# A change to a kernel

A Trainium2 kernel in Tile. Each change is traced through the code before it is run; then its result is given, and at the end why.

## The inputs

From the reference program:

~~~python
D_MODEL = 1024
BATCH = 1
SEQ = 2048
DEPTH = 1
GRID_W = 64
CTX_LEN = 256
D_MIX = D_MODEL
D_CONV = D_MIX // 2
CONV_W = 3
D_MLSTM = D_MIX - D_CONV
N_HEADS = 4
HEAD_DIM = D_MLSTM // N_HEADS
CHUNK = 128
N_EXPERTS = 16
CAPACITY_FACTOR = 2
D_EXPERT = 1408
N_MOD = 6
EPS = 1e-6
D_PROJ = 3 * D_CONV + 4 * D_MLSTM + 4 * N_HEADS
kernel_name = "hybrid_conv_mlstm_ecmoe_dit"
_drawn_inputs = setup_inputs
def setup_inputs(seed: int = 0) -> dict:
    key = jax.random.key(seed)
    ks = jax.random.split(key, 24)
    def nrm(k, shape, s):
        return jax.random.normal(k, shape, jnp.float32) * s
    d = D_MODEL
    gate_b = jnp.stack([nrm(ks[10], (DEPTH, N_HEADS), 0.1),
                        3.0 + 3.0 * jax.random.uniform(ks[11], (DEPTH, N_HEADS), jnp.float32),
                        nrm(ks[12], (DEPTH, N_HEADS), 0.1),
                        3.0 + 3.0 * jax.random.uniform(ks[13], (DEPTH, N_HEADS), jnp.float32)], axis=1)
    return {
        "x": nrm(ks[0], (BATCH, SEQ, d), 1.0),
        "c": nrm(ks[1], (BATCH, d), 1.0),
        "ctx": nrm(ks[2], (BATCH, CTX_LEN, d), 1.0),
        "c_ctx": nrm(ks[3], (d,), 1.0),
        "w_mod": nrm(ks[4], (DEPTH, d, N_MOD * d), 0.5 * d ** -0.5),
        "b_mod": nrm(ks[5], (DEPTH, N_MOD * d), 0.01),
        "g_norm1": 1.0 + nrm(ks[6], (DEPTH, d), 0.02),
        "g_norm2": 1.0 + nrm(ks[7], (DEPTH, d), 0.02),
        "w_in": nrm(ks[8], (DEPTH, d, D_PROJ), d ** -0.5),
        "w_out": nrm(ks[9], (DEPTH, D_MIX, d), D_MIX ** -0.5),
        "conv_w": nrm(ks[14], (DEPTH, CONV_W, D_CONV), CONV_W ** -0.5),
        "conv_b": nrm(ks[15], (DEPTH, D_CONV), 0.01),
        "gate_b": gate_b,
        "g_head": 1.0 + nrm(ks[16], (DEPTH, N_HEADS, HEAD_DIM), 0.02),
        "w_router": nrm(ks[17], (DEPTH, d, N_EXPERTS), d ** -0.5),
        "w_gate_e": nrm(ks[18], (DEPTH, N_EXPERTS, d, D_EXPERT), d ** -0.5),
        "w_up_e": nrm(ks[19], (DEPTH, N_EXPERTS, d, D_EXPERT), d ** -0.5),
        "w_down_e": nrm(ks[20], (DEPTH, N_EXPERTS, D_EXPERT, d), D_EXPERT ** -0.5),
        "g_final": 1.0 + nrm(ks[21], (d,), 0.02),
    }
def setup_inputs(seed=0):
    import zlib
    import numpy as np
    out = dict(_drawn_inputs(seed))
    spreads = {}
    factors = {'ctx': 23.16,
     'c_ctx': 26.624,
     'b_mod': 3.801,
     'g_norm1': 4.785,
     'g_norm2': 8.0,
     'conv_b': 64.0,
     'g_head': 64.0,
     'g_final': 7.401}
    for name, (base, spread) in spreads.items():
        noise = np.random.default_rng([zlib.crc32(name.encode()), seed]).standard_normal(out[name].shape)
        drawn = base * np.exp(spread * noise) if base else spread * noise
        out[name] = __import__('jax').numpy.asarray(drawn.astype(out[name].dtype))
    for name, factor in factors.items():
        out[name] = (out[name] * factor).astype(out[name].dtype)
    return out
~~~

## The kernel

This version passes the check below. Parts that the changes do not touch are left out, as marked.

~~~python
from contextlib import ExitStack
import concourse.bass as bass
import concourse.tile as tile
from concourse import mybir
from concourse._compat import with_exitstack
from concourse.masks import make_identity
F32 = mybir.dt.float32
F32R = mybir.dt.float32r
BF16 = mybir.dt.bfloat16
I32 = mybir.dt.int32
AF = mybir.ActivationFunctionType
ALU = mybir.AluOpType
AX = mybir.AxisListType
PSUM = bass.MemoryType.PSUM
DRAM = bass.MemoryType.DRAM
P = 128
D = 1024
KD = D // P
SEQ = 2048
NCTX = 256
NH = 4
NE = 16
CAP = 2 * SEQ // NE
DF = 1408
NFT = DF // P
EPS = 1e-6
ROW = 64
NCH = SEQ // P
XW = D + NE
NDV = 4
QO, KO, TO, VO, CO, SO, YO, PKW = 0, 512, 1024, 1536, 2052, 2568, 3080, 3592
@with_exitstack
def kernel_body(ctx, tc, x, c, cx, c_ctx, w_mod, b_mod, g_norm1, g_norm2, w_in, w_out, conv_w, conv_b,
                       gate_b, g_head, w_router, w_gate_e, w_up_e, w_down_e, g_final, out):
    nc = tc.nc
    V, S, G, T = nc.vector, nc.scalar, nc.gpsimd, nc.tensor
# ... lines 37 to 42 left out
    con = ctx.enter_context(tc.tile_pool(name="con", bufs=1))
    tiny = ctx.enter_context(tc.tile_pool(name="tiny", bufs=2))
    wrawp = ctx.enter_context(tc.tile_pool(name="wrawp", bufs=2))
    whip = ctx.enter_context(tc.tile_pool(name="whip", bufs=3))
    dram = ctx.enter_context(tc.tile_pool(name="dram", bufs=1, space=DRAM))
    PK = [dram.tile([P, SO], F32, name=f"PK{i}") for i in range(NCH)]
    PG = [dram.tile([P, PKW - SO], F32, name=f"PG{i}") for i in range(NCH)]
    MR = dram.tile([2, NCH, NH * P], F32, name="MR")
    XN = dram.tile([SEQ, XW], F32, name="XN")
    ACC = dram.tile([SEQ, D], F32, name="ACC")
    ident = con.tile([P, P], F32, name="ident")
    make_identity(nc, ident)
    ones = con.tile([P, P], F32, name="ones")
    V.memset(ones, 1.0)
    Tf = con.tile([P, P], F32, name="Tf")
    G.affine_select(out=Tf, in_=ones, pattern=[[1, P]], compare_op=ALU.is_ge, fill=0.0, base=0, channel_multiplier=-1)
    Tb = con.tile([P, P], F32, name="Tb")
    G.affine_select(out=Tb, in_=ones, pattern=[[-1, P]], compare_op=ALU.is_ge, fill=0.0, base=0, channel_multiplier=1)
    nhalf = con.tile([P, 1], F32, name="nhalf")
    V.memset(nhalf, -0.5)
    sg = con.tile([P, 2 * P], F32, name="sg")
    tbs = con.tile([P, 5, 8], F32, name="tbs")
    stp = con.tile([P, 5, 8], F32, name="stp")
    rowc = con.tile([P, 8], F32, name="rowc")
    def rsqrt(dst, src, scale, n):
        w = tiny.tile([P, n], F32, name="rs_w", tag=f"rs_w{n}")
        G.tensor_scalar(w, src, scale, EPS, op0=ALU.mult, op1=ALU.add)
        G.tensor_tensor(dst, w, nhalf.to_broadcast([P, n]), op=ALU.pow)
    def load_w(src, rows, cols):
        raw = wrawp.tile([P, rows, cols], F32, name="wraw", tag="wraw")
        nc.sync.dma_start(raw, src)
        return raw
    def split_w(raw, rows, cols, after=None):
        hi = whip.tile([P, rows, cols], F32R, name="whi", tag="whi")
        if after is not None:
            S.activation(hi[:, 0, 0:1], after, AF.Copy)
        S.activation(hi, raw, AF.Copy)
        lo = whip.tile([P, rows, cols], F32R, name="wlo", tag="wlo")
        V.tensor_sub(lo, raw, hi.bitcast(F32))
        return hi, lo
    vcol = con.tile([P, 96], F32, name="vcol")
    lc = con.tile([P, KD, 2], F32, name="lc")
    A1 = con.tile([P, KD, 2], F32, name="A1")
    B1 = con.tile([P, KD, 2], F32, name="B1")
    A2 = con.tile([P, KD], F32, name="A2")
    B2 = con.tile([P, KD], F32, name="B2")
    e1B = con.tile([P, NCH, NH], F32, name="e1B")
    wtB = con.tile([P, NCH, NH], F32, name="wtB")
    wra = con.tile([P, KD, NE], F32, name="wra")
    lgc = con.tile([P, NE], F32, name="lgc")
    ml2b = con.tile([P, D], F32, name="ml2b")
    ml5b = con.tile([P, D], F32, name="ml5b")
    def mod_row_bcast(psp, wk, row, q, evac):
        raw = load_w(w_mod[:, row * D + q * 256:row * D + (q + 1) * 256].rearrange("(k p) n -> p k n", p=P), KD, 256)
        acc = wk.tile([P, 256], F32, name="macc", bufs=2)
        V.tensor_scalar(acc, raw[:, 0, :], lc[:, 0, 0:1], None, op0=ALU.mult)
        for k in range(1, KD):
            V.scalar_tensor_tensor(acc, raw[:, k, :], lc[:, k, 0:1], acc, op0=ALU.mult, op1=ALU.add)
        evac(acc)
    UA = con.tile([P, 2, NCH, NH], F32, name="UA")
    BA = con.tile([P, 2, NCH, NH], F32, name="BA")
    WI = con.tile([P, 2, NCH, NH], F32, name="WI")
    FL = con.tile([P, 2, NCH, NH], F32, name="FL")
    UMB = con.tile([P, NCH, NH], F32, name="UMB")
    BLB = con.tile([P, NCH, NH], F32, name="BLB")
    CMB = con.tile([16, 4, P], F32, name="CMB")
    MB = con.tile([P, NCH + 1, NH], F32, name="MB")
    Cb0 = con.tile([P, NH, P + 1], F32, name="Cb0")
    gbb = con.tile([P, 16], F32, name="gbb")
    nc.gpsimd.dma_start(gbb, gate_b.rearrange("o a b -> o (a b)").broadcast_to([P, 16]))
    ghb = con.tile([P, 512], F32, name="ghb")
    nc.gpsimd.dma_start(ghb, g_head.rearrange("o a b -> o (a b)").broadcast_to([P, 512]))
    left, right = ExitStack(), ExitStack()
    def pool(st, name, bufs, **kw):
        return st.enter_context(tc.tile_pool(name=name, bufs=bufs, reuse_waits="tile", **kw))
    if True:
# ... lines 119 to 124 left out
        def prep_x(src, nt, xts=None):
            ssq = tiny.tile([P, 4], F32, name="ssq")
            rst = tiny.tile([P, 4], F32, name="rst")
            if xts is None:
                xts = []
                for t in range(nt):
                    xt = wk.tile([P, D], F32, name="xt", bufs=4)
                    nc.sync.dma_start(xt, src[t * P:(t + 1) * P, :])
                    xts.append(xt)
            for t, xt in enumerate(xts):
                xq = wk.tile([P, D], BF16, name="xq", bufs=1)
# ... lines 136 to 139 left out
        def prep_k(xn, k, s, h, st):
# ... lines 141 to 143 left out
            pt = ptr.tile([P, 512], F32, name="pt", tag="tr")
            for t in range(nt):
                T.transpose(pt[:, t * P:(t + 1) * P], xn[t][:, k * P:(k + 1) * P], ident)
            if ntok == 512 or k % 2 == 0:
                st[0] = hp.tile([P, 512], F32R, name="hhi", tag="hhi")
                st[1] = hp.tile([P, 512], F32R, name="hlo", tag="hlo")
# ... lines 150 to 153 left out
            hf = wl.tile([P, 512], F32, name="hf", bufs=2)
# ... lines 155 to 159 left out
        def prep(src, ntok, s):
            h, st = ([], []), [None, None]
            xn = prep_x(src, ntok // P)
            for k in range(KD):
                prep_k(xn, k, s, h, st)
            return h
        wms = []
        for q in range(4):
            for r in range(2):
                if q == 0:
                    m = (wk.tile([P, KD, 256], F32, name="wm", tag="KT", bufs=1) if r else
                         wrawp.tile([P, KD, 256], F32, name="wm", tag="wraw"))
                else:
                    m = whip.tile([P, KD, 256], F32, name="wm", tag="wlo" if r else "whi")
                wms.append(m)
        vrow = wk.tile([72, P], F32, name="vrow", tag="wkk", bufs=1)
# ... lines 176 to 179 left out
        vrow2 = wk.tile([24, P], F32, name="vrow2", tag="Cst1", bufs=1)
# ... lines 181 to 184 left out
        def wm_load(q):
            for r in range(2):
                o_ = r * D + q * 256
                nc.sync.dma_start(wms[q * 2 + r], w_mod[:, o_:o_ + 256].rearrange("(k p) n -> p k n", p=P))
# ... lines 189 to 194 left out
        for t in range(4):
            xt = wk.tile([P, D], F32, name="xt", bufs=4)
# ... lines 197 to 201 left out
        lcr = wk.tile([16, P], F32, name="lcr", tag="Kt", bufs=2)
        S.activation(lcr, vrow[0:16, :], AF.Silu)
        pv = psm.tile([P, 512], F32, name="pv", tag="sm")
        T.transpose(pv[:, 0:16], lcr, ident[:16, :16])
        V.tensor_copy(lc.rearrange("p k s -> p s k"), pv[:, 0:16].rearrange("p (s k) -> p s k", s=2))
        pv = psm.tile([P, 512], F32, name="pv", tag="sm")
# ... lines 208 to 213 left out
        for q in range(4):
            pmf = psm.tile([P, 512], F32, name="pm", tag="sm")
            pm = pmf[:, 0:8].rearrange("p (r i s) -> p r i s", r=2, i=2)
            for r in range(2):
                pr = pmm.tile([P, 512], F32, name="pr", tag="mm")
                for k in range(KD):
                    T.matmul(pr[:2, :256], lc[:, k, :], wms[q * 2 + r][:, k, :], start=k == 0, stop=k == KD - 1)
                mrow = wk.tile([2, 256], F32, name="mrow", tag="cm" if r else "ur", bufs=1)
# ... lines 222 to 239 left out
        wg = wl.tile([P, KD, 16], F32, name="wg", bufs=1)
        nc.gpsimd.dma_start(wg, w_in[:, 3584:3600].rearrange("(k p) n -> p k n", p=P))
        wgp = wl.tile([P, 2, KD, 32], F32R, name="wgp", bufs=1)
        zr = wl.tile([P, KD, 16], F32, name="zr", bufs=1)
# ... lines 244 to 248 left out
        sel = wl.tile([32, 16], F32, name="sel", bufs=1)
        V.tensor_add(sel, ident[:32, 0:16], ident[:32, 16:32])
        mstate = {}
        def gates(h, nch, blk):
# ... lines 253 to 255 left out
            pg = pmm.tile([P, 512], F32, name="pg", tag="mm")
# ... lines 257 to 259 left out
            gsb = wl.tile([32, 512], F32, name="gsb", tag="hf", bufs=2)
            V.tensor_copy(gsb[:, :ntok], pg[:32, :ntok])
            p2 = psm.tile([P, 512], F32, name="p2", tag="sm")
            for t in range(nch):
                T.matmul(p2[:, t * 16:(t + 1) * 16], gsb[:, t * P:(t + 1) * P], sel, start=True, stop=True)
            Gs = wk.tile([P, 4, 16], F32, name="Gs", bufs=1)
# ... lines 266 to 268 left out
            fv = wk.tile([P, 2, 4, NH], F32, name="fv", bufs=1)
            lf = wk.tile([P, 2, 4, NH], F32, name="lf", bufs=1)
            e = wk.tile([P, 2, 4, NH], F32, name="ge", bufs=1)
# ... lines 272 to 279 left out
            pb = psm.tile([P, 512], F32, name="pb", tag="sm")
# ... lines 281 to 284 left out
            bL = wk.tile([P, 2, 4, NH], F32, name="bL", bufs=1)
            V.tensor_copy(bL[:, :, :nch], pb[:, 2 * nn:4 * nn].rearrange("p (d c h) -> p d c h", d=2, h=NH))
            if blk is None:
                bt = wk.tile([P, 2, 2, NH], F32, name="bt", bufs=1)
                ut = wk.tile([P, 2, 2, NH], F32, name="ut", bufs=1)
# ... lines 290 to 296 left out
            uc = wk.tile([P, 2, 4, NH], F32, name="uc", bufs=1)
            V.tensor_copy(uc[:, :, :nch], ut)
            pu = psm.tile([P, 512], F32, name="pu", tag="sm")
            for d in range(2):
                T.transpose(pu[:nn, d * P:(d + 1) * P], uc[:, d, :nch].rearrange("p c h -> p (c h)"), ident)
            ur = wk.tile([16, 2, P], F32, name="ur", bufs=1)
            V.tensor_copy(ur[:nn], pu[:nn, 0:2 * P].rearrange("p (d t) -> p d t", d=2))
            cm = wk.tile([16, 2, P], F32, name="cm", bufs=1)
            V.tensor_tensor_scan(cm[:nn, 0], ur[:nn, 0], ur[:nn, 0], -3e38, op0=ALU.max, op1=ALU.max)
            V.tensor_tensor_scan(cm[:nn, 1, ::-1], ur[:nn, 1, ::-1], ur[:nn, 1, ::-1], -3e38, op0=ALU.max, op1=ALU.max)
            dg = wk.tile([16, 2, 16], F32, name="dg", bufs=1)
            V.tensor_scalar(dg[:nn, 0, :nn], ident[:nn, :nn], cm[:nn, 0, P - 1:P], None, op0=ALU.mult)
            V.tensor_scalar(dg[:nn, 1, :nn], ident[:nn, :nn], cm[:nn, 1, 0:1], None, op0=ALU.mult)
            pum = psm.tile([P, 512], F32, name="pum", tag="sm")
            for d in range(2):
                T.matmul(pum[:, d * nn:(d + 1) * nn], ones[:nn, :], dg[:nn, d, :nn], start=True, stop=True)
            um = wk.tile([P, 2, 4, NH], F32, name="um", bufs=1)
            V.tensor_copy(um[:, :, :nch], pum[:, :2 * nn].rearrange("p (d c h) -> p d c h", d=2, h=NH))
            res = {}
            def chain(d, mprev, umx, bl):
                Mn = wk.tile([P, 4, NH], F32, name="Mn", bufs=1)
                V.tensor_max(Mn[:, :nch], mprev, umx)
                e1 = wk.tile([P, 4, NH], F32, name=f"e1{d}", bufs=2)
                V.tensor_sub(e1[:, :nch], mprev, Mn[:, :nch])
                S.activation(e1[:, :nch], e1[:, :nch], AF.Exp)
                wt = wk.tile([P, 4, NH], F32, name=f"wt{d}", bufs=2)
                V.tensor_sub(wt[:, :nch], uc[:, d, :nch], Mn[:, :nch])
                S.activation(wt[:, :nch], wt[:, :nch], AF.Exp)
                res[d] = (e1, wt)
            mF = wk.tile([P, 5, NH], F32, name="mF", bufs=2)
# ... lines 327 to 335 left out
            if blk is None:
                mBc = wk.tile([P, 3, NH], F32, name="mBc", bufs=1)
# ... lines 338 to 341 left out
                chain(1, mBc[:, 1:3], um[:, 1, :nch], bL)
                V.tensor_copy(MB[:, NCH], mBc[:, 0])
            else:
                V.tensor_copy(UMB[:, blk * 4:blk * 4 + 4], um[:, 1])
                V.tensor_copy(CMB[:, blk], cm[:, 1])
                mrows(0, blk, mF[:, 0:4], cm[:, 0], wk, psm)
            return res
        def mrows(d, blk, mprev, cmx, wk, psm):
            mp = wk.tile([P, 16], F32, name="mp", bufs=1)
            V.tensor_copy(mp.rearrange("p (c h) -> p c h", h=NH), mprev)
            jk = wk.tile([16, 16], F32, name="jk", bufs=1)
            col = wk.tile([16, 1], F32, name="mcol", bufs=1)
            V.scalar_tensor_tensor(jk, mp[:16], 1.0, ident[:16, :16], op0=ALU.mult, op1=ALU.mult, accum_out=col)
            rm = wk.tile([16, P], F32, name="rm", bufs=2)
            V.tensor_scalar(rm, cmx, col, None, op0=ALU.max)
            nc.scalar.dma_start(MR[d, blk * 4:blk * 4 + 4].rearrange("c (h t) -> (c h) t", h=NH), rm)
            pM = psm.tile([P, 512], F32, name="pM", tag="sm")
            T.transpose(pM[:, :16], rm, ident[:16, :16])
            wi = WI[:, d, blk * 4:blk * 4 + 4].rearrange("p c h -> p (c h)")
            V.tensor_sub(wi, mp, pM[:, :16])
            S.activation(wi, wi, AF.Exp)
            fl = FL[:, d, blk * 4:blk * 4 + 4].rearrange("p c h -> p (c h)")
            V.tensor_tensor(fl, BA[:, d, blk * 4:blk * 4 + 4].rearrange("p c h -> p (c h)"), pM[:, :16], op=ALU.add)
            S.activation(fl, fl, AF.Exp, scale=-1.0)
        def wtile(n0):
            raw = load_w(w_in[:, n0:n0 + 256].rearrange("(k p) n -> p k n", p=P), KD, 256)
            return split_w(raw, KD, 256)
        def wstat(w, i, h, ntok):
            hi, lo = w
            his, los = h
            ps = pmm.tile([P, 512], F32, name="ps", tag="mm")
            for k in range(KD):
                wh = hi[:, k, i * P:(i + 1) * P]
                T.matmul(ps[:, :ntok], wh, his[k], start=k == 0, stop=False)
                T.matmul(ps[:, :ntok], wh, los[k], start=False, stop=False)
                T.matmul(ps[:, :ntok], lo[:, k, i * P:(i + 1) * P], his[k], start=False, stop=k == KD - 1)
            return ps
        def hstat(w, h, t):
            hi, lo = w
            his, los = h
            ps = pmm.tile([P, 512], F32, name="ps", tag="mm")
            for k in range(KD):
                hh = his[k][:, t * P:(t + 1) * P]
                T.matmul(ps[:, :256], hh, hi[:, k, :], start=k == 0, stop=False)
                T.matmul(ps[:, :256], hh, lo[:, k, :], start=False, stop=False)
                T.matmul(ps[:, :256], los[k][:, t * P:(t + 1) * P], hi[:, k, :], start=False, stop=k == KD - 1)
            return ps
        Cst = {}
        def state_update(KT, t, V1, st, d, Kt=None, first=False):
            e1, wt = st
            wkk = wk.tile([P, NH, P], F32, name="wkk", bufs=1)
            V.tensor_tensor(wkk, Kt, wt[:, t].unsqueeze(2).to_broadcast([P, NH, P]), op=ALU.mult)
            if d == 1 and first is False:
                Cn = Cb0
            else:
                Cn = wk.tile([P, NH, P + 1], F32, name=f"Cst{d}", bufs=2 if d == 0 else 1)
            for hp_ in range(2):
                pu = psm.tile([P, 512], F32, name="pU", tag="sm")
                for i in range(2):
                    hh = hp_ * 2 + i
                    T.matmul(pu[:, i * 129:(i + 1) * 129], wkk[:, hh, :], V1[:, hh, :], start=True, stop=True)
                if first:
                    V.tensor_copy(Cn[:, hp_ * 2:hp_ * 2 + 2], pu[:, :258].rearrange("p (h v) -> p h v", h=2))
                else:
                    for i in range(2):
                        hh = hp_ * 2 + i
                        V.scalar_tensor_tensor(Cn[:, hh], Cst[d][:, hh], e1[:, t, hh:hh + 1],
                                               pu[:, i * 129:(i + 1) * 129], op0=ALU.mult, op1=ALU.add)
            Cst[d] = Cn
        def ktok(KT, t):
            pk = ptr.tile([P, 512], F32, name="pk", tag="tr")
            for hh in range(NH):
                T.transpose(pk[:, hh * P:(hh + 1) * P], KT[:, hh, t * P:(t + 1) * P], ident)
            Kt = wk.tile([P, NH, P], F32, name="Kt", bufs=2)
            S.activation(Kt, pk.rearrange("p (h k) -> p h k", h=NH), AF.Copy)
            return Kt
        KTc = wk.tile([P, NH, NCTX], F32, name="KTc", bufs=4, tag="xt")
        V1cc = wk.tile([P, 2, NH, P + 1], F32, name="V1c", bufs=4, tag="xt")
        V1c = [V1cc[:, 0], V1cc[:, 1]]
        for t in range(2):
            V.memset(V1c[t][:, :, P:P + 1], 1.0)
        pl2 = {}
        cbs = [Cb0]
        def loads(ch):
            pk = pl2["w"].tile([P, SO], F32, name="pk", bufs=2)
            nc.sync.dma_start(pk, PK[ch])
            mb = pl2["w"].tile([P, 2, NH, P], F32, name="mb", bufs=2)
            for d in range(2):
                nc.sync.dma_start(mb[:, d].rearrange("p h t -> p (h t)"), MR[d, ch:ch + 1].broadcast_to([P, 512]))
            return pk, mb
        def stage_a(ch, pk, mb):
            Cb = cbs[0]
            qT = pk[:, QO:QO + 512].rearrange("p (h t) -> p h t", h=NH)
            kT = pk[:, KO:KO + 512].rearrange("p (h t) -> p h t", h=NH)
            Kt = pk[:, TO:TO + 512].rearrange("p (h t) -> p h t", h=NH)
            V1 = pk[:, VO:VO + 516].rearrange("p (h t) -> p h t", h=NH)
            Cf = pk[:, CO:CO + 516].rearrange("p (h t) -> p h t", h=NH)
            G.affine_select(out=mb[:, 0], in_=mb[:, 0], pattern=[[0, NH], [1, P]], compare_op=ALU.is_ge, fill=3e38,
                            base=0, channel_multiplier=-1)
            G.affine_select(out=mb[:, 1], in_=mb[:, 1], pattern=[[0, NH], [-1, P]], compare_op=ALU.is_ge, fill=3e38,
                            base=0, channel_multiplier=1)
            for d in range(2):
                for hh in range(NH):
                    S.activation(mb[:, d, hh], mb[:, d, hh], AF.Exp, scale=-1.0, bias=UA[:, d, ch, hh:hh + 1])
            pP = pl2["sm"].tile([P, NH, P], F32, name="pP", tag="sm")
            for hh in range(NH):
                T.matmul(pP[:, hh], kT[:, hh], qT[:, hh], start=True, stop=True)
            for d in range(2):
                V.tensor_tensor(mb[:, d], pP, mb[:, d], op=ALU.mult)
            yield
            num = pl2["w"].tile([P, 2, NH, P + 1], F32, name="num", bufs=2)
            Cd = (Cf, Cb)
            for d in range(2):
                for hp_ in range(2):
                    pa = pl2["ab"].tile([P, 2, P + 1], F32, name="pa", tag="ab")
                    for i in range(2):
                        hh = hp_ * 2 + i
                        T.matmul(pa[:, i], qT[:, hh], Cd[d][:, hh], start=True, stop=True)
                    pb = pl2["ab"].tile([P, 2, P + 1], F32, name="pb", tag="ab")
                    for i in range(2):
                        hh = hp_ * 2 + i
                        T.matmul(pb[:, i], mb[:, d, hh], V1[:, hh], start=True, stop=True)
                        S.activation(num[:, d, hh], pa[:, i], AF.Copy, scale=WI[:, d, ch, hh:hh + 1])
                    V.tensor_tensor(num[:, d, hp_ * 2:hp_ * 2 + 2], num[:, d, hp_ * 2:hp_ * 2 + 2], pb, op=ALU.add)
            den = pl2["w"].tile([P, 2, NH], F32, name="den", bufs=2)
            V.scalar_tensor_tensor(den, num[:, :, :, P], -1.0, num[:, :, :, P], op0=ALU.mult, op1=ALU.max)
            V.tensor_tensor(den, den, FL[:, :, ch], op=ALU.max)
            V.reciprocal(den, den)
            hm = pl2["w"].tile([P, NH, P], F32, name="hm", bufs=2)
            for hh in range(NH):
                V.tensor_scalar(hm[:, hh], num[:, 0, hh, 0:P], den[:, 0, hh:hh + 1], None, op0=ALU.mult)
                V.scalar_tensor_tensor(hm[:, hh], num[:, 1, hh, 0:P], den[:, 1, hh:hh + 1], hm[:, hh],
                                       op0=ALU.mult, op1=ALU.add)
            hs = pl2["w"].tile([P, NH], F32, name="hs", bufs=2)
            for hh in range(NH):
                S.activation(num[:, 0, hh, 0:P], hm[:, hh], AF.Square, accum_out=hs[:, hh:hh + 1])
            hr = pl2["w"].tile([P, NH], F32, name="hr", bufs=2)
            rsqrt(hr, hs, 1.0 / P, NH)
            yield
            if ch > 0:
                wkk = pl2["w"].tile([P, NH, P], F32, name="wkk", bufs=1)
                V.tensor_tensor(wkk, Kt, wtB[:, ch].unsqueeze(2).to_broadcast([P, NH, P]), op=ALU.mult)
                Cn = pl2["w"].tile([P, NH, P + 1], F32, name="Cn", bufs=2)
                for hp_ in range(2):
                    pu = pl2["ab"].tile([P, 2, P + 1], F32, name="pu", tag="ab")
                    for i in range(2):
                        hh = hp_ * 2 + i
                        T.matmul(pu[:, i], wkk[:, hh], V1[:, hh], start=True, stop=True)
                    for i in range(2):
                        hh = hp_ * 2 + i
                        V.scalar_tensor_tensor(Cn[:, hh], Cb[:, hh], e1B[:, ch, hh:hh + 1], pu[:, i],
                                               op0=ALU.mult, op1=ALU.add)
                cbs[0] = Cn
            yield hm, hr, pk
        for blk in range(4):
            KT = wk.tile([P, NH, 512], F32, name="KT", bufs=1)
            for j in range(2):
                w = wtile(2048 + j * 256)
                if blk == 0:
                    for i in range(2):
                        ps = wstat(w, i, hc, NCTX)
                        S.activation(KTc[:, j * 2 + i, :], ps[:, :NCTX], AF.Copy)
                for i in range(2):
                    ps = wstat(w, i, h, 512)
                    S.activation(KT[:, j * 2 + i, :], ps, AF.Copy)
            if blk == 0:
                pv = psm.tile([P, 512], F32, name="pv", tag="sm")
                T.transpose(pv[:, :24], vrow2, ident[:24, :24])
                V.tensor_copy(vcol[:, 72:96], pv[:, :24])
            V1s = [wk.tile([P, NH, P + 1], F32, name="V1", bufs=4) for _ in range(4)]
            for j in range(2):
                w = wtile(2560 + j * 256)
                if blk == 0:
                    for t in range(2):
                        ps = hstat(w, hc, t)
                        V.tensor_copy(V1c[t][:, j * 2:j * 2 + 2, 0:P], ps[:, :256].rearrange("p (h v) -> p h v", h=2))
                for t in range(4):
                    if j == 0:
                        V.memset(V1s[t][:, :, P:P + 1], 1.0)
                    ps = hstat(w, h, t)
                    V.tensor_copy(V1s[t][:, j * 2:j * 2 + 2, 0:P], ps[:, :256].rearrange("p (h v) -> p h v", h=2))
            if blk == 0:
                gc = gates(hc, 2, None)
            gl = gates(h, 4, blk)
            if blk == 0:
                for d in range(2):
                    for n, t in enumerate((0, 1) if d == 0 else (1, 0)):
                        state_update(KTc, t, V1c[t], gc[d], d, Kt=ktok(KTc, t), first=n == 0)
            for j in range(2):
                w = wtile(1536 + j * 256)
                for i in range(2):
                    ps = wstat(w, i, h, 512)
                    qt = wl.tile([P, 512], F32, name="qt", tag="hf", bufs=2)
                    S.activation(qt, ps, AF.Copy, scale=P ** -0.5)
                    for t in range(4):
                        o_ = QO + (j * 2 + i) * P
                        nc.scalar.dma_start(PK[blk * 4 + t][:, o_:o_ + P], qt[:, t * P:(t + 1) * P])
            for t in range(4):
                ch = blk * 4 + t
                st = nc.scalar
                st.dma_start(PK[ch][:, CO:CO + 516], Cst[0].rearrange("p h v -> p (h v)"))
                Kt = ktok(KT, t)
                if ch < NCH - 1:
                    state_update(KT, t, V1s[t], gl[0], 0, Kt=Kt)
                st.dma_start(PK[ch][:, TO:TO + 512], Kt.rearrange("p h k -> p (h k)"))
                st.dma_start(PK[ch][:, VO:VO + 516], V1s[t].rearrange("p h k -> p (h k)"))
                st.dma_start(PK[ch][:, KO:KO + 512].rearrange("p (h t) -> p h t", h=NH), KT[:, :, t * P:(t + 1) * P])
            if blk == 3:
                V.scalar_tensor_tensor(A2, A2, 1.0, vcol[:, 72:80], op0=ALU.add, op1=ALU.mult)
                for hh in range(NH):
                    V.tensor_tensor_scan(MB[:, NCH - 1::-1, hh], UMB[:, ::-1, hh], BLB[:, ::-1, hh], MB[:, NCH, hh:hh + 1],
                                         op0=ALU.max, op1=ALU.add)
                MnB = wk.tile([P, NCH, NH], F32, name="MnB", bufs=1)
# ... lines 555 to 561 left out
                wr = wk.tile([P, KD, NE], F32, name="wr", bufs=1)
                nc.sync.dma_start(wr, w_router[0].rearrange("(k p) e -> p k e", p=P))
                V.tensor_tensor(wra, wr, A2.unsqueeze(2).to_broadcast([P, KD, NE]), op=ALU.mult)
                b2r = wk.tile([P, KD, P], F32, name="b2r", tag="xt", bufs=4)
                V.tensor_copy(b2r, B2.unsqueeze(2).to_broadcast([P, KD, P]))
                pcr = psm.tile([P, 512], F32, name="pcr", tag="sm")
# ... lines 568 to 573 left out
                pl2["sm"] = pool(right, "p2sm", 1, space=PSUM, side="right")
                ahead = [list(stage_a(NCH - 1, *loads(NCH - 1)))[-1]]
            hnext = prep(x[(blk + 1) * 512:(blk + 2) * 512], 512, 0) if blk < 3 else None
            row = blk + 2
            def mod_tile(q, row=row):
                def ev_b(acc, dst=(ml2b if row == 2 else ml5b), q=q):
                    pq = pmm.tile([P, 512], F32, name="pq", tag="mm")
                    bq = wl.tile([1, 256], F32, name="bq", bufs=2)
                    nc.gpsimd.dma_start(bq, b_mod[0:1, row * D + q * 256:row * D + (q + 1) * 256])
                    T.matmul(pq[:, :256], ones, acc, start=True, stop=False)
                    T.matmul(pq[:, :256], ones[0:1, :], bq, start=False, stop=True)
                    S.activation(dst[:, q * 256:(q + 1) * 256], pq[:, :256], AF.Copy)
                def ev_c(acc, dst=(B2 if row == 3 else A2), q=q, v0=(40 if row == 3 else 48)):
                    pq = pmm.tile([P, 512], F32, name="pq", tag="mm")
                    for i in range(2):
                        T.matmul(pq[:, i:i + 1], acc[:, i * P:(i + 1) * P], ones[:, 0:1], start=True, stop=True)
                    V.tensor_tensor(dst[:, q * 2:q * 2 + 2], vcol[:, v0 + q * 2:v0 + q * 2 + 2], pq[:, 0:2], op=ALU.add)
                mod_row_bcast(psm, wl, row, q, ev_b if row in (2, 5) else ev_c)
            for j in range(2):
                mod_tile(j)
                w = wtile(3072 + j * 256)
                for t in range(4):
                    so = wl.tile([P, 256], F32, name="so", bufs=2)
# ... lines 597 to 601 left out
            for j in range(2):
# ... lines 603 to 605 left out
                for i in range(2):
                    ps = wstat(w, i, h, 512)
                    cst = wl.tile([P, 512], F32, name="cs", bufs=2)
# ... lines 609 to 612 left out
                for i in range(2):
# ... lines 614 to 616 left out
                    y = wl.tile([P, 512], F32, name="y", bufs=2)
# ... lines 618 to 636 left out
    if True:
# ... lines 638 to 640 left out
        def loads_b(ch):
            pg = wk.tile([P, PKW - SO], F32, name="pg", bufs=2)
            nc.sync.dma_start(pg, PG[ch])
            xt = wk.tile([P, D], F32, name="xt", bufs=2)
            nc.sync.dma_start(xt, x[ch * P:(ch + 1) * P, :])
            return pg, xt
        def stage_b(ch, hm, hr, pk, pg, xt):
            so = pg[:, :512]
            yc = pg[:, 512:].rearrange("p (h t) -> p h t", h=NH)
            for hh in range(NH):
                V.scalar_tensor_tensor(hm[:, hh], hm[:, hh], hr[:, hh:hh + 1], so[:, hh * P:(hh + 1) * P],
                                       op0=ALU.mult, op1=ALU.mult)
            yh = wk.tile([P, KD, P], F32R, name="yh", bufs=2)
            yl = wk.tile([P, KD, P], F32R, name="yl", bufs=2)
            S.activation(yh[:, 0:4], yc, AF.Copy)
            V.tensor_sub(yl[:, 0:4], yc, yh.bitcast(F32)[:, 0:4])
            pt = ptr.tile([P, NH, P], F32, name="pt", tag="tr")
            for hh in range(NH):
                T.transpose(pt[:, hh], hm[:, hh], ident)
            S.activation(yh[:, 4:8], pt, AF.Copy)
            V.tensor_sub(yl[:, 4:8], pt, yh.bitcast(F32)[:, 4:8])
            x2 = wk.tile([P, D], F32, name="x2", bufs=2)
            for half in range(2):
                po = pop.tile([P, 512], F32, name="po", tag="po")
                if half:
                    yield x2
                wsl = slice(half * 512, (half + 1) * 512)
                for n_, k in enumerate((4, 5, 6, 7, 0, 1, 2, 3)):
                    if half and n_ == 4:
                        yield x2
                    T.matmul(po, yh[:, k], woh[k][:, wsl], start=n_ == 0, stop=False)
                    T.matmul(po, yh[:, k], wol[k][:, wsl], start=False, stop=False)
                    T.matmul(po, yl[:, k], woh[k][:, wsl], start=False, stop=n_ == KD - 1)
                V.tensor_tensor(x2[:, wsl], po, xt[:, wsl], op=ALU.add)
            nc.scalar.dma_start(ACC[ch * P:(ch + 1) * P, :], x2)
            xs = wk.tile([P, XW], F32, name="xs", bufs=3)
            ss = wk.tile([P, 1], F32, name="ss", bufs=2)
            S.activation(xs[:, :D], x2, AF.Square, accum_out=ss)
            sr = wk.tile([P, 1], F32, name="sr", bufs=2)
            rsqrt(sr, ss, 1.0 / D, 1)
            V.tensor_scalar(xs[:, :D], x2, sr, None, op0=ALU.mult)
            yield xs, x2, sr
        def c_half(xT, x2, half):
            pt = ptr.tile([P, NH, P], F32, name="pt", tag="tr")
            for i in range(4):
                k = half * 4 + i
                T.transpose(pt[:, i], x2[:, k * P:(k + 1) * P], ident)
            if half:
                V.tensor_copy(xT[:, 4:8], pt)
            else:
                S.activation(xT[:, 0:4], pt, AF.Copy)
        def stage_c(ch, xs, sr, xT, tail=None):
            pl = ptr.tile([P, 512], F32, name="pl", tag="tr")
            for half in range(2):
                if half and tail is not None:
                    tail()
                for k in range(half * 4, half * 4 + 4):
                    T.matmul(pl[:, :NE], xT[:, k], wra[:, k], start=k == 0, stop=k == KD - 1)
            lg = wk.tile([P, NE], F32, name="lg", bufs=2)
            V.scalar_tensor_tensor(lg, pl[:, :NE], sr, lgc, op0=ALU.mult, op1=ALU.add)
            nm = wk.tile([P, 1], F32, name="nm", bufs=2)
            V.tensor_reduce(nm, lg, axis=AX.X, op=ALU.max, negate=True)
            sm = wk.tile([P, 1], F32, name="sm", bufs=2)
            S.activation(lg, lg, AF.Exp, bias=nm, accum_out=sm)
            V.reciprocal(sm, sm)
            V.tensor_scalar(xs[:, D:XW], lg, sm, None, op0=ALU.mult)
            nc.scalar.dma_start(XN[ch * P:(ch + 1) * P, :], xs)
            return xs
        def stage_d(ch, xs):
            pt = ptr.tile([P, NH, P], F32, name="pt", tag="tr")
            T.transpose(pt[:NE, 0], xs[:, D:XW], ident)
            if ch < 2:
                V.tensor_copy(sg[:NE, ch * P:(ch + 1) * P], pt[:NE, 0])
                return
            at = wk.tile([NE, P], F32, name="at", bufs=2)
            V.tensor_copy(at, pt[:NE, 0])
            nc.scalar.dma_start(sg[(ch // 2) * NE:(ch // 2 + 1) * NE, (ch % 2) * P:(ch % 2 + 1) * P], at)
        tbi = wk.tile([P, 8], I32, name="tbi", bufs=1)
        G.iota(tbi, pattern=[[1, 8]], base=0, channel_multiplier=0)
        q8 = wk.tile([P, 8], F32, name="q8", bufs=1)
        V.tensor_copy(q8, tbi)
        for i in range(5):
            V.tensor_scalar(tbs[:, i], q8, float(8 ** (4 - i)), None, op0=ALU.mult)
            V.memset(stp[:, i], float(8 ** (4 - i)))
        V.memset(rowc[:, 0:NDV + 1], float(SEQ - CAP))
        V.memset(rowc[:, NDV + 1:8], float(SEQ - 2 * CAP))
        bl, slt = Tf, Tb
        dfi = wk.tile([P, P], I32, name="dfi", bufs=1)
        G.iota(dfi, pattern=[[1, P]], base=P, channel_multiplier=-1)
        V.tensor_scalar(dfi, dfi, NE - 1, None, op0=ALU.bitwise_and)
        V.tensor_scalar(bl, dfi, 0.0, None, op0=ALU.is_equal)
        G.affine_select(out=slt, in_=bl, pattern=[[1, P]], compare_op=ALU.is_gt, fill=0.0, base=0, channel_multiplier=-1)
        woh, wol = {}, {}
        for n_, k2 in enumerate((2, 3, 0, 1)):
            raw = load_w(w_out[k2 * 2 * P:(k2 + 1) * 2 * P, :].rearrange("(k p) n -> p k n", p=P), 2, D)
            if n_ < 3:
                hi = whip.tile([P, 2, D], F32R, name="whi", tag="whi")
                lo = whip.tile([P, 2, D], F32R, name="wlo", tag="wlo")
            else:
                hi = wk.tile([P, 2, D], F32R, name="whi3", bufs=1)
                lo = wk.tile([P, 2, D], F32R, name="wlo3", bufs=1)
            V.tensor_mul(raw, raw, ml2b.unsqueeze(1).to_broadcast([P, 2, D]))
            S.activation(hi, raw, AF.Copy)
            V.tensor_sub(lo, raw, hi.bitcast(F32))
            woh[2 * k2], woh[2 * k2 + 1] = hi[:, 0], hi[:, 1]
            wol[2 * k2], wol[2 * k2 + 1] = lo[:, 0], lo[:, 1]
        ra, rb = ahead[0], None
        def new_xT():
            return wk.tile([P, KD, P], F32, name="xT", bufs=1)
        rc = None
        for ch in range(NCH - 2, -1, -1):
            ga = stage_a(ch, *loads(ch))
            next(ga)
            if rc is not None:
                stage_d(ch + 3, rc)
            if rb is not None:
                xT = new_xT()
                c_half(xT, rb[1], 0)
                c_half(xT, rb[1], 1)
            gb = stage_b(ch + 1, *ra, *loads_b(ch + 1))
            next(gb)
            next(ga)
            next(gb)
            nb = next(gb)
            if rb is not None:
                rc = stage_c(ch + 2, rb[0], rb[2], xT)
            ra, rb = next(ga), nb
        gb = stage_b(0, *ra, *loads_b(0))
        next(gb)
        stage_d(2, rc)
        xT = new_xT()
        c_half(xT, rb[1], 0)
        c_half(xT, rb[1], 1)
        x2 = next(gb)
        rc = stage_c(1, rb[0], rb[2], xT)
        xT = new_xT()
        c_half(xT, x2, 0)
        nb = next(gb)
        stage_d(1, rc)
        rc = stage_c(0, nb[0], nb[2], xT, tail=lambda: c_half(xT, x2, 1))
        stage_d(0, rc)
    left.close()
    right.close()
    lst = ctx.enter_context(tc.tile_pool(name="lst", bufs=1, reuse_waits="tile"))
    AH = lst.tile([P, 2, 8, NE], BF16, name="AHi")
    RB = lst.tile([P, NE, 16, 4], BF16, name="RB")
    i128 = lst.tile([P, P], BF16, name="i128")
    with tc.tile_pool(name="rt", bufs=1, reuse_waits="tile") as rt, tc.tile_pool(name="rtp", bufs=2, space=PSUM, reuse_waits="tile") as rtp:
        i128i = rt.tile([P, P], I32, name="i128i")
        G.iota(i128i, pattern=[[1, P]], base=1, channel_multiplier=0)
        G.tensor_copy(i128, i128i)
        jci = rt.tile([P, 2, 8, 2], I32, name="jci")
        G.iota(jci[:, :, :, 0], pattern=[[1, 2], [2, 8]], base=0, channel_multiplier=0)
        G.iota(jci[:, :, :, 1], pattern=[[0, 2], [0, 8]], base=0, channel_multiplier=1)
        jpc = rt.tile([P, 2, 8, 2], BF16, name="jpc")
        G.tensor_copy(jpc, jci)
        cnt = rt.tile([P, 8], F32, name="cnt")
        V.memset(cnt, 0.0)
        jks = [rt.tile([P, 2 * P], BF16, name=f"jk{q}") for q in range(1, 8)]
        js = rt.tile([P, 8], F32, name="js")
        nj = rt.tile([P, 1], F32, name="nj")
        def select(key, first):
            cand = rt.tile([P, 8], F32, name="cand", bufs=3)
            V.tensor_scalar(cand, tbs[:, 0], first - 0.5, None, op0=ALU.add)
            for i in range(5):
                for q in range(1, NDV + 1):
                    V.tensor_scalar(jks[q - 1], key, cand[:, q:q + 1], 0.0, op0=ALU.is_lt, op1=ALU.add,
                                    accum_out=cnt[:, q:q + 1])
                for q in range(NDV + 1, 8):
                    S.activation(jks[q - 1], key, AF.Sign, scale=-1.0, bias=cand[:, q:q + 1], accum_out=cnt[:, q:q + 1])
                ct = rt.tile([P, 8], F32, name="ctb", bufs=2)
                if i < 4:
                    G.tensor_scalar(ct, tbs[:, i + 1], cand[:, 0:1], None, op0=ALU.add)
                else:
                    G.tensor_scalar(ct, cand[:, 0:1].to_broadcast([P, 8]), 0.5, None, op0=ALU.add)
                pn = rtp.tile([P, 512], F32, name="pn", tag="pn")
                T.matmul(pn[:, :8], bl, cnt, start=True, stop=True)
                V.scalar_tensor_tensor(js[:, 1:8], pn[:, 1:8], 1.0, rowc[:, 1:8], op0=ALU.mult, op1=ALU.is_le, accum_out=nj)
                cand = rt.tile([P, 8], F32, name="cand", bufs=3)
                V.scalar_tensor_tensor(cand, stp[:, i], nj, ct, op0=ALU.mult, op1=ALU.add)
            return cand[:, 0:1]
        sgi = sg.bitcast(I32)
        ki = rt.tile([P, 2 * P], I32, name="ki")
        top = rt.tile([P, 2 * P], F32, name="top")
        V.tensor_scalar(ki, sgi, 15, None, op0=ALU.logical_shift_right)
        V.tensor_copy(top, ki)
        kj = rt.tile([P, 2 * P], I32, name="kj")
        V.tensor_scalar(kj, sgi, 32767, None, op0=ALU.bitwise_and)
        low = rt.tile([P, 2 * P], F32, name="low")
        G.tensor_scalar(low, kj, 1.0, None, op0=ALU.add)
        tt = select(top, 0.0)
        key = rt.tile([P, 2 * P], F32, name="key")
        V.tensor_scalar(key, top, tt, 65536.0, op0=ALU.is_gt, op1=ALU.mult)
        V.scalar_tensor_tensor(top, top, tt, low, op0=ALU.is_equal, op1=ALU.mult)
        V.tensor_add(key, key, top)
        kt = select(key, 1.0)
        gt = rt.tile([P, 2 * P], BF16, name="gt")
        V.tensor_scalar(gt, key, kt, None, op0=ALU.is_gt)
        eq = rt.tile([P, 2 * P], BF16, name="eq")
        V.tensor_scalar(eq, key, kt, None, op0=ALU.is_equal)
        sc = rt.tile([P, 2, 2 * P], F32, name="sc")
        zz = rt.tile([P, 2 * P], BF16, name="zz")
        V.memset(zz, 0.0)
        V.tensor_tensor_scan(sc[:, 0], gt, zz, 0.0, op0=ALU.add, op1=ALU.add)
        V.tensor_tensor_scan(sc[:, 1], eq, zz, 0.0, op0=ALU.add, op1=ALU.add)
        pn = rtp.tile([P, 512], F32, name="pn", tag="pn")
        T.matmul(pn[:, 0:1], bl, sc[:, 0, 2 * P - 1:2 * P], start=True, stop=True)
        T.matmul(pn[:, 1:3], slt, sc[:, :, 2 * P - 1], start=True, stop=True)
        off = rt.tile([P, 4], F32, name="off")
        V.tensor_copy(off[:, 0:3], pn[:, 0:3])
        lim = rt.tile([P, 1], F32, name="lim")
        V.tensor_add(lim, off[:, 0:1], off[:, 2:3])
        V.tensor_scalar(lim, lim, -1.0, float(CAP), op0=ALU.mult, op1=ALU.add)
        G.tensor_add(off[:, 3:4], off[:, 1:2], off[:, 2:3])
        V.scalar_tensor_tensor(eq, sc[:, 1], lim, eq, op0=ALU.is_le, op1=ALU.mult)
        V.tensor_add(gt, gt, eq)
# ... lines 857 to 859 left out
        pn = rtp.tile([P, 512], F32, name="pn", tag="pn")
        for i in range(2):
            T.transpose(pn[:, i * P:(i + 1) * P], sc[:, 0, i * P:(i + 1) * P], ident)
        hib = rt.tile([P, 2, 8, NE], BF16, name="hib")
# ... lines 864 to 873 left out
    with tc.tile_pool(name="xw", bufs=2, reuse_waits="tile") as xraw, tc.tile_pool(name="xh", bufs=2, reuse_waits="tile") as xhi, \
            tc.tile_pool(name="ex", bufs=2, reuse_waits="tile") as wk, \
            tc.tile_pool(name="exmm", bufs=3, space=PSUM, reuse_waits="tile") as pmm, \
            tc.tile_pool(name="extr", bufs=1, space=PSUM, reuse_waits="tile") as ptr, \
            tc.tile_pool(name="exac", bufs=4, space=PSUM, reuse_waits="tile") as pac:
        def xprep(e):
            oh = wk.tile([P, 2, 8, P], BF16, name="oh", bufs=1)
# ... lines 881 to 884 left out
            pi = ptr.tile([P, 512], F32, name="pi", tag="tr")
# ... lines 886 to 888 left out
            ic = wk.tile([P, 4], F32, name="ic", bufs=1)
            V.tensor_copy(ic, pi[:, 0:4])
            idx = wk.tile([P, 2], I32, name="idx", bufs=3)
            icv = ic.rearrange("p (h f) -> p f h", f=2)
            V.scalar_tensor_tensor(idx[:, ::-1], icv[:, 0], float(P), icv[:, 1], op0=ALU.mult, op1=ALU.add)
            gxs = [wk.tile([P, XW], F32, name="gx", bufs=2) for _ in range(2)]
# ... lines 895 to 897 left out
            gg = wk.tile([P, 2], F32, name="gg", bufs=2)
            for hf_ in range(2):
                V.tensor_copy(gg[:, hf_:hf_ + 1], gxs[hf_][:, D + e:D + e + 1])
            xh = wk.tile([P, KD, 2 * P], F32R, name="xh", bufs=2)
            xl = wk.tile([P, KD, 2 * P], F32R, name="xl", bufs=2)
            for k2 in range(KD // 2):
                pt = ptr.tile([P, 2, 2 * P], F32, name="ptx", tag="tr")
# ... lines 905 to 908 left out
                for i in range(2):
                    k = k2 * 2 + i
                    S.activation(xh[:, k], pt[:, i], AF.Identity, scale=A2[:, k:k + 1], bias=B2[:, k:k + 1])
                    xf = wk.tile([P, 2 * P], F32, name="xf", bufs=2)
# ... lines 913 to 915 left out
        def wsplit_d(src, rows, gate=None, after=None):
            raw = xraw.tile([P, rows, D], F32, name="draw", tag="draw")
            if gate is not None:
                V.tensor_copy(raw[:, 0, 0:1], gate)
            nc.sync.dma_start(raw, src)
            hi = xhi.tile([P, rows, D], F32R, name="dhi", tag="dhi")
            if after is not None:
                S.activation(hi[:, 0, 0:1], after, AF.Copy)
            S.activation(hi, raw, AF.Copy)
            lo = xhi.tile([P, rows, D], F32R, name="dlo", tag="dlo")
            V.tensor_sub(lo, raw, hi.bitcast(F32))
            return hi, lo
# ... lines 928 to 930 left out
        def rms(a, q):
            fs = wk.tile([P, 1], F32, name="fs", bufs=2)
            S.activation(q, a, AF.Square, accum_out=fs)
            fr = wk.tile([P, 1], F32, name="fr", bufs=2)
            rsqrt(fr, fs, 1.0 / D, 1)
            return fr
        def early(t):
            a = wk.tile([P, D], F32, name="ea", tag="yv" if t % 2 else "ea", bufs=2 if t % 2 else 1)
            nc.sync.dma_start(a, ACC[t * P:(t + 1) * P, :])
            q = wk.tile([P, D], BF16, name="eq", tag="oh", bufs=1)
            fr = rms(a, q)
            V.scalar_tensor_tensor(a, a, fr, gfb, op0=ALU.mult, op1=ALU.mult)
            nc.sync.dma_start(out[t * P:(t + 1) * P, :], a)
# ... lines 944 to 957 left out
        def rows(e, hf_):
            return bass.IndirectOffsetOnAxis(ap=idx_of[e][:, hf_:hf_ + 1], axis=0)
        idx_of = {}
        def finish(e, xp, accs, hfs=(0, 1)):
            gg = xp[2]
            idx_of[e] = xp[3]
            for hf_ in hfs:
                yv = wk.tile([P, D], F32, name="yv", bufs=2)
                if e >= NE - 2:
                    ar = wk.tile([P, XW], F32, name="gx", bufs=2)[:, :D]
# ... lines 968 to 979 left out
                q = wk.tile([P, D], BF16, name="eq", tag="oh", bufs=1)
# ... lines 981 to 986 left out
        for e in range(NE):
# ... lines 988 to 990 left out
            for pr in range(npair):
# ... lines 992 to 1001 left out
                for i in range(n):
                    ps = pmm.tile([P, 2, 2 * P], F32, name="psx", tag="mm")
# ... lines 1004 to 1010 left out
                    sgt = wk.tile([P, 2 * P], F32, name="sgt", bufs=2)
                    S.activation(sgt, ps[:, 0], AF.Silu)
                    V.tensor_tensor(sgt, ps[:, 1], sgt, op=ALU.mult)
                    hh = wk.tile([P, 2 * P], F32R, name="hh", bufs=4)
                    S.activation(hh, sgt, AF.Copy)
                    hl = wk.tile([P, 2 * P], F32R, name="hl", bufs=4)
# ... lines 1017 to 1019 left out
                if pend and not (e == NE - 1 and last):
                    pe, pxp, paccs, ppr, plast = pend.pop()
                    if paccs is None:
                        paccs = [pac.tile([P, 512], F32, name="ac", tag="ac") for _ in range(4)]
# ... lines 1024 to 1043 left out
_INS = ["x", "c", "ctx", "c_ctx", "w_mod", "b_mod", "g_norm1", "g_norm2", "w_in", "w_out", "conv_w", "conv_b",
        "gate_b", "g_head", "w_router", "w_gate_e", "w_up_e", "w_down_e", "g_final"]
_OUTS = [((1, SEQ, D), "float32")]
def kernel(**inputs):
# ... lines 1048 to 1052 left out
    for name in _INS:
        a = _np.ascontiguousarray(inputs[name])
        arrays[f"in_{name}_dram"] = a
        args.append(nc.dram_tensor(f"in_{name}_dram", a.shape, mybir.dt.from_np(a.dtype), kind="ExternalInput").ap())
    for i, (shape, dtype) in enumerate(_OUTS):
        dt = mybir.dt.from_np(_np.dtype(dtype))
        args.append(nc.dram_tensor(f"out_{i}_dram", shape, dt, kind="ExternalOutput").ap())
# ... lines 1060 to 1064 left out
~~~

## The check

Each version is built for the chip and then run in the instruction-level simulator with its race detector on. The run must end, and the outputs must be finite and agree with the reference within bounds. A version can fail by a data race, a semaphore race, a deadlock, NaN or inf, wrong values, a read of memory that it has not written, or a refusal by the build. The simulator fills memory that was never written with NaN and refuses most reads of bytes that still belong to an earlier tile. Tile gives a tile its slot at its first write; tiles of one tag take their slots in the order in which the code first writes them, while other ready work may be reordered; a deadlock over slots is found when the kernel is built.

## Change 1, to the kernel above

~~~diff
--- before.py
+++ after.py
@@ -430,7 +430,6 @@
                 nc.sync.dma_start(mb[:, d].rearrange("p h t -> p (h t)"), MR[d, ch:ch + 1].broadcast_to([P, 512]))
             return pk, mb
         def stage_a(ch, pk, mb):
-            Cb = cbs[0]
             qT = pk[:, QO:QO + 512].rearrange("p (h t) -> p h t", h=NH)
             kT = pk[:, KO:KO + 512].rearrange("p (h t) -> p h t", h=NH)
             Kt = pk[:, TO:TO + 512].rearrange("p (h t) -> p h t", h=NH)
@@ -449,6 +448,7 @@
             for d in range(2):
                 V.tensor_tensor(mb[:, d], pP, mb[:, d], op=ALU.mult)
             yield
+            Cb = cbs[0]
             num = pl2["w"].tile([P, 2, NH, P + 1], F32, name="num", bufs=2)
             Cd = (Cf, Cb)
             for d in range(2):
@@ -748,9 +748,10 @@
         def new_xT():
             return wk.tile([P, KD, P], F32, name="xT", bufs=1)
         rc = None
+        ga = stage_a(NCH - 2, *loads(NCH - 2))
+        next(ga)
         for ch in range(NCH - 2, -1, -1):
-            ga = stage_a(ch, *loads(ch))
-            next(ga)
+            gn = None
             if rc is not None:
                 stage_d(ch + 3, rc)
             if rb is not None:
@@ -761,10 +762,14 @@
             next(gb)
             next(ga)
             next(gb)
+            if ch > 0:
+                gn = stage_a(ch - 1, *loads(ch - 1))
+                next(gn)
             nb = next(gb)
             if rb is not None:
                 rc = stage_c(ch + 2, rb[0], rb[2], xT)
             ra, rb = next(ga), nb
+            ga = gn
         gb = stage_b(0, *ra, *loads_b(0))
         next(gb)
         stage_d(2, rc)
~~~

### Trace

1. Hunks in order.
   - Hunk 1 drops `Cb = cbs[0]` from the head of `stage_a`.
   - Hunk 2 puts it after the first `yield`, before `num`.
   - Hunk 3 creates `ga` for chunk 14 before the loop, runs its first segment, and replaces the loop-head creation by `gn = None`.
   - Hunk 4 creates `gn = stage_a(ch - 1, *loads(ch - 1))` when `ch > 0`, between the second and third `next(gb)`, and ends with `ga = gn`. Tags reached early are `pk` (2 slots), `mb` (2 slots) and `pP` (tag `sm`, 1 slot); DRAM reads are `PK` and `MR`.

2. Does the first segment use `Cb`? It holds the five views of `pk`, the two `affine_select` calls, the `Exp` activations, the `pP` matmuls on `kT` and `qT`, and the products into `mb`. None names `Cb`. Its first use is `Cd = (Cf, Cb)`, after the new binding. The third segment reads the same generator-local name in `scalar_tensor_tensor(Cn[:, hh], Cb[:, hh], ...)`, so every read follows the binding.

3. Which state does each chunk see? Chunk 15 was exhausted by `list(stage_a(...))`, bound `Cb0` and left `cbs[0] = Cn(15)`. In trip ch=14, `next(ga)` runs segment 2 and binds Cn(15). The early segment 1 of chunk 13 binds nothing. Then `ra, rb = next(ga), nb` runs segment 3 of chunk 14 and stores Cn(14). Trip 13 binds Cn(14) in its segment 2. In a middle trip, ch=7, Cn(8) is bound, as the recurrence needs. With the old binding line, an early start would have captured Cn(9) for chunk 7; the moved line prevents exactly that.

4. Yield counts. `stage_a` yields three times: one `next` before or late in the previous trip, then two in its own trip. The value taken into `ra` is therefore `hm, hr, pk`. `stage_b` yields at the start of half 1, at `n_ == 4`, and at the end; the third gives `xs, x2, sr`. That count is unchanged. At ch=0, `gn` stays None, `ra = next(ga)` still uses the live generator of chunk 0, and the None in `ga` is never advanced afterwards.

5. Can `pk` starve? At trip 14, `loads(13)` is traced while pk(14) still has segment 3 readers (`Kt`, `V1`) to come. Two slots exist: pk(15) and pk(14). The new tile takes the slot of pk(15), whose last reads, `wkk` and the `pu` matmuls, were traced in `ahead`. At ch=7, pk(6) replaces pk(8), whose segment 3 closed in the previous trip. `stage_b` accepts `pk` but its body never reads it. Every release needed lies earlier in the code, so no cycle forms.

6. `mb` and `pP`. mb(6) replaces mb(8), last read by `T.matmul(pb[:, i], mb[:, d, hh], ...)` in segment 2 of chunk 8. pP(6) needs the only `sm` slot; pP(7) was last read by the vector products before chunk 7's first yield. Both are free by earlier work.

7. Does the new matmul break an open accumulation? It lands while `po` of half 1 has four of its eight k steps issued. The Trainium skill's PSUM page says `first_mm` clears written-bits only over its own 2 KiB bank and written quadrants. pP is 128 x 4 x 128 fp32, one full 2 KiB bank from another pool, and its language of slots keeps live tiles in separate banks. So the bits of `po` survive its remaining accumulating matmuls.

8. Are the early inputs written? `PK`, `MR`, `UA`, `WI`, `FL` belong to the earlier block; the visible writers are the `PK` stores and `mrows`. The lines that fill direction 1 are left out, but `ahead` and the pre-loop chunk 14 already follow the first block, so moving a later chunk by part of a trip crosses none of them.

9. Other rotating tiles. `Cn` (2 slots) is still allocated in segment 3: Cn(6) replaces Cn(8), last read in chunk 7's segment 3 as `Cb`. `num`, `den`, `hm`, `hr` keep their order. `stage_d` follows segment 1 as before, and touches `tr`, `sg` and `at` only. No tile is added, so space does not grow.

10. Weighing: no fault was found. The riskiest access is pk(ch-1) loaded while pk(ch) is live; the two-slot `pk` and the finished third segment of chunk ch+1 close it. The moved `Cb = cbs[0]` closes the stale-state question. The forecast is a pass.

Verdict before the run: it passes the check (chance of passing: 95 in 100).

### Result

The version passed the check.

## Why change 1 passed

A near version deadlocked:

~~~text
DeadlockException: Deadlock detected!
Tile wraw_10769 (needed by I-10770, InstDMACopy from kernel.py::73) is waiting for a slot of tag 'wraw' (without tag= or offset=, a tile's tag is its name) of pool 'wrawp' (bufs=2); all of that tag's slots are held by wraw_10635, wraw_10642.
Tile Cn_7379 (needed by I-7383, InstTensorScalarPtr from kernel.py::492) is waiting for a slot of tag 'Cn' (without tag= or offset=, a tile's tag is its name) of pool 'p2a' (bufs=2); all of that tag's slots are held by Cn_6207, Cn_7169.
[cut]
~~~

From that version to this one:

~~~diff
--- before.py
+++ after.py
@@ -431,5 +431,4 @@
             return pk, mb
         def stage_a(ch, pk, mb):
-            Cb = cbs[0]
             qT = pk[:, QO:QO + 512].rearrange("p (h t) -> p h t", h=NH)
             kT = pk[:, KO:KO + 512].rearrange("p (h t) -> p h t", h=NH)
@@ -450,4 +449,5 @@
                 V.tensor_tensor(mb[:, d], pP, mb[:, d], op=ALU.mult)
             yield
+            Cb = cbs[0]
             num = pl2["w"].tile([P, 2, NH, P + 1], F32, name="num", bufs=2)
             Cd = (Cf, Cb)
~~~

`Cn` has two slots, and a tile's slot comes back only after its last reader. This change opens chunk ch-1's `stage_a` before chunk ch's third segment has stored its `Cn` in `cbs[0]`. `Cb = cbs[0]` now stands after the first `yield`, so it runs in the next trip. Chunk 13 therefore reads Cn(14), while Cn(15) had its last reader in chunk 14's third segment. Cn(13) can take that slot.

With the line at the head, chunk 13 would bind Cn(15) as well. Its own update `V.scalar_tensor_tensor(Cn[:, hh], Cb[:, hh], ...)` would write Cn(13) while still reading Cn(15). Cn(13) needs a slot, Cn(14) is live for a later chunk, and Cn(15) is released only by instructions that need Cn(13).

The message fits: `Cn_7379` waits while `Cn_6207` and `Cn_7169` hold both slots. These are likely chunks 13, 15 and 14. The `wraw` wait, at the DMA in `load_w`, is likely work held up behind that, though the message does not show which call it is.

The rule, slot at first write and release after all accessors, comes from Tile's behaviour and the message. That build gave no program, so the stale state it would have computed was not run.

On a chip. No chip run of this version is shown, and a pass in the simulator leaves that open.

The trace in hindsight. The forecast was right. Steps 3 and 9 decided it: the binding after the `yield`, and "last read in chunk 7's segment 3 as `Cb`", which frees a slot for the next `Cn`. Step 3 saw the early binding only as stale state; the near version shows it also blocks the slot.

Step 8 is false in "`ahead` and the pre-loop chunk 14 already follow the first block": `ahead` is built inside it, under `if blk == 3:`; only chunk 14 follows. Step 9 is false in "touches `tr`, `sg` and `at` only": `stage_d` also reads `xs` and `ident`.

Step 8 rested on left-out direction 1 writers, and no writer of `UA` is printed; step 7 on the left-out `po` pool. The pass settles these doubts for the simulator only.

To carry over. When a generator segment is started one iteration early, check where it binds loop-carried tiles. A binding before the previous iteration's update picks a tile one step older, and with two slots the next tile can then wait on its own writer, which is still a reader of the older tile.
